# A change to a kernel

A Trainium2 kernel in raw Bass. Each change is traced through the code before it is run; then its result is given, and at the end why.

## The inputs

From the reference program:

~~~python
D_MODEL = 1024
BATCH = 1
SEQ = 512
DEPTH = 2
MEM_LEN = 256
MIX_W = D_MODEL
GROUP_W = MIX_W // 4
N_FOX_HEADS = 4
N_SB_HEADS = 4
N_MLA_HEADS = 4
N_MEM_HEADS = 4
HEAD_DIM = GROUP_W // 4
MLA_Q_RANK = 256
MLA_KV_RANK = 128
MLA_NOPE = HEAD_DIM
MLA_ROPE = 32
MLA_V = GROUP_W // N_MLA_HEADS
ROPE_THETA = 10000.0
BLOCK_Q = 128
LN_EPS = 1e-5
RMS_EPS = 1e-6
FOX_FORGET_BIAS_INIT = 3.0
DEEPNORM_ALPHA = (2 * DEPTH) ** 0.25
DEEPNORM_BETA = (8 * DEPTH) ** -0.25
SPLIT_SIZES = (GROUP_W, GROUP_W, GROUP_W, N_FOX_HEADS,
               GROUP_W, GROUP_W, GROUP_W,
               MLA_Q_RANK, MLA_KV_RANK, MLA_ROPE,
               GROUP_W,
               MIX_W)
IN_COLS = sum(SPLIT_SIZES)
GRID_W = 64
CTX_LEN = 256
HEAD_DIM_2 = 64
A_Q_HEADS = 8
A_KV_HEADS = 2
A_GROUP = A_Q_HEADS // A_KV_HEADS
A_WINDOW = 128
A_BLOCK = 128
B_HEADS = 4
NA_ROWS = 8
NA_COLS = 16
C_CHANNELS = 256
C_CONV_WIDTH = 31
A_Q_W = A_Q_HEADS * HEAD_DIM_2
A_KV_W = A_KV_HEADS * HEAD_DIM_2
def setup_inputs(seed=0):
    out = dict(first_inputs(seed))
    for name, value in second_inputs(seed + 1).items():
        if name != "x":
            out[name + "_2"] = value
    return out
def setup_inputs(seed=0):
    import zlib
    import numpy as np
    out = dict(_drawn_inputs(seed))
    spreads = {}
    factors = {'mem': 3.756,
     'ln_in_g': 2.74,
     'ln_in_b': 2.899,
     'mem_ln_g': 8.0,
     'mem_ln_b': 8.0,
     'b_forget': 64.0,
     'mla_q_norm_g': 8.0,
     'w_mla_q_up': 2.838,
     'mla_kv_norm_g': 8.0,
     'w_mem_kv': 3.435,
     'ctx_2': 200.0,
     'b_mod_2': 8.0,
     'a_sink_2': 195.213,
     'nat_bias_2': 64.0,
     'conv_b_2': 8.0,
     'conv_ln_g_2': 8.0,
     'conv_ln_b_2': 44.87,
     'c_ctx_2': 4.021}
    for name, (base, spread) in spreads.items():
        noise = np.random.default_rng([zlib.crc32(name.encode()), seed]).standard_normal(out[name].shape)
        drawn = base * np.exp(spread * noise) if base else spread * noise
        out[name] = jnp.asarray(drawn.astype(out[name].dtype))
    for name, factor in factors.items():
        out[name] = (out[name] * factor).astype(out[name].dtype)
    return out
~~~

## The kernel

This version passes the check below. Parts that the changes do not touch are left out, as marked.

~~~python
from contextlib import ExitStack
import numpy as np
import concourse.bass as bass
from concourse import mybir
F32 = mybir.dt.float32
BF16 = mybir.dt.bfloat16
I32 = mybir.dt.int32
U32 = mybir.dt.uint32
ALU = mybir.AluOpType
ACT = mybir.ActivationFunctionType
AX = mybir.AxisListType.X
P = 128
# ... lines 13 to 15 left out
NT = SEQ // P
CTX = 256
NC = CTX // P
DEPTH = 2
HEADS = 4
HD = 64
ROPE = 32
MLA_QK = HD + ROPE
# ... lines 24 to 50 left out
V_CLNG = V_CONVB + DEPTH * 2
V_CLNB = V_CLNG + DEPTH * 2
V_MQG = V_CLNB + DEPTH * 2
V_MKVG = V_MQG + DEPTH * 2
V_BF = V_MKVG + DEPTH
# ... lines 56 to 79 left out
    half = ROPE // 2
# ... lines 81 to 99 left out
def build_program(nc, a, known, banks, sem_names):
    counts, marks, places, sems = {}, {}, {}, {}
    frozen = [False]
    with ExitStack() as ctx:
        def sb(name, shape, dt=F32):
            return ctx.enter_context(nc.sbuf_tensor(name, shape, dt))
        def sem(name):
            if name not in sems:
                sems[name] = ctx.enter_context(nc.semaphore(name))
            return sems[name]
        def done(name, event=None, by=1):
            if not frozen[0]:
                counts[name] = counts.get(name, 0) + by
                marks[(name, event)] = counts[name]
            return sem(name), by
        def at(name, event=None):
            return sem(name), known.get((name, event), 1)
# ... lines 117 to 142 left out
        col = sb("col", [P, 80])
# ... lines 144 to 150 left out
        xt = kz[:, :, :].rearrange("p a b -> p (a b)").rearrange("p (r d) -> p r d", r=2)
# ... lines 152 to 206 left out
        def cst(o, n=P, rows=slice(0, P)):
# ... lines 208 to 213 left out
        def res(t):
            return hc[:, t - NT, :] if ctile(t) else h[:, t, :]
# ... lines 216 to 236 left out
        def load_slot(eng, key, src):
# ... lines 238 to 242 left out
            elif n >= RING:
                eng.wait_ge(*at(*banks.get(("last", slot_keys[n - RING]), ("job_done", None))))
# ... lines 245 to 252 left out
        def last_use(key, job):
            places[("last", key)] = ("job_done", job)
# ... lines 255 to 261 left out
        def units_of(ph):
            kind, l, part = ph
            n = NC if kind in ("ca", "cb") else NT
            return [(ph, t, hh) for t in range(n) for hh in range(HEADS)]
        def keys_of(u):
# ... lines 267 to 269 left out
            if kind in ("mem", "ca", "cb"):
                return NC
            if kind == "wa":
                return (2 if t in (0, NT - 1) else 3) + NC
            return NT + NC
# ... lines 275 to 303 left out
        def ring_col(first):
            return lambda u: col[:, first + seq[u] % UC:first + 1 + seq[u] % UC]
# ... lines 306 to 328 left out
        def s_psum(u):
            return psflat[:, slice(*score_span(u))]
        def p_sbuf(u):
            return probs[:, slice(*probs_span(u))]
# ... lines 333 to 339 left out
        def pe_t_job(pe, job, slot_key, rhs, n, last=True):
# ... lines 341 to 345 left out
            if last:
                last_use(slot_key, job)
        def pe_n_job(pe, job, slot_key, lhs, tiles, last=True):
# ... lines 349 to 355 left out
            if last:
                last_use(slot_key, job)
        def pe_scores(pe, u):
# ... lines 359 to 373 left out
            else:
# ... lines 375 to 381 left out
                parts += [(q, KC[0:KROWS, part, c * P:(c + 1) * P], w + c * P) for c in range(NC)]
# ... lines 383 to 490 left out
        MODS = 3
        def mods_at(ph, i, delay):
            kind, l = ph[0], ph[1]
            if kind not in MOD_STEPS:
                return None
            group = MODS * (4 * l + ("fox", "sb", "mla", "mem").index(kind))
            for n, step in enumerate(MOD_STEPS[kind]):
                if i - delay == step:
                    return mod_order[group + n]
            return None
        MOD_STEPS = {"fox": (0, 2, 17), "sb": (0, 2, 15), "mem": (0, 4)}
        def mod_of_tail(l):
            return mod_order[MODS * 4 * (l + 1) - 1]
        def mods_of_mla(l):
            return mod_order[MODS * (4 * l + 2):MODS * (4 * l + 3)]
        def pe_head(pe, st, t):
            kind = st[0]
            pe.wait_ge(*at("tile_ready", (st, t)))
            src = res(t) if kind == "plain" else xt[:, t % 2, :]
            for half in range(2):
                job = ("turn", st, t, half)
                b = open_job(pe, job)
                for c in range(4):
                    o = (4 * half + c) * P
                    mm = nc.tensor.transpose(ps[:, b, c * P:(c + 1) * P], src[:, o:o + P], ident)
                mm.then_inc(*done("job_done", job))
        def pe_route(pe, st, t):
            job = ("route", st, t)
            b = open_job(pe, job)
            pe.wait_ge(sem("router_landed"), 16 * (st[1] + 1))
            for k in range(KD):
                if k % 4 == 0:
                    pe.wait_ge(*emptied(("turn", st, t, k // 4)))
# ... lines 524 to 531 left out
        def mixer_tiles(l):
            return [NT + t for t in range(NC)] * (l == 0) + list(range(NT))
# ... lines 534 to 538 left out
        def pe_out(pe, st, lhs, t, slots, first, last, between=None):
            for half in range(2):
# ... lines 541 to 552 left out
                if last and half == 1:
# ... lines 554 to 593 left out
        def pe_first_block(pe, l):
# ... lines 595 to 680 left out
            for c in range(2):
                pe_n_job(pe, ("memv", l, c), w1(l, "mv", c), hcT, NC)
# ... lines 683 to 690 left out
            nxt = ("plain", l + 1) if l + 1 < DEPTH else ("pre", 0)
# ... lines 692 to 714 left out
        def pe_second_block(pe, l):
            ht = (hT, hcT)
            def q_job(c):
                pe_t_job(pe, ("aq", l, c, 0), w1(2 + l, "aq", c), hT, SEQ, last=l > 0)
# ... lines 719 to 721 left out
            def conv_in(r):
                for name in ("a", "g"):
                    for c in range(2):
                        pe_t_job(pe, (name, l, c, r), w1(2 + l, name, c), ht[r], (SEQ, CTX)[r],
                                 last=r == streams(l, "a")[-1])
# ... lines 727 to 730 left out
            pe.wait_ge(*emptied(("turn", ("pre", l), NT - 1, 1)))
            conv_in(0)
            for t in range(NT, NT + NC):
                pe_head(pe, ("pre", l), t)
            wide_jobs()
            pe.wait_ge(*emptied(("turn", ("pre", l), NT + NC - 1, 1)))
            if l == 0:
                conv_in(1)
            for r in (0, 1):
                pe_n_job(pe, ("av", l, 0, r), w1(2 + l, "av", 0), ht[r], (NT, NC)[r], last=r == 1)
            for c in range(2):
                pe_t_job(pe, ("bk", l, c, 1), w1(2 + l, "bk", c), hcT, CTX, last=False)
            for c in range(2):
                pe_n_job(pe, ("bv", l, c, 1), w1(2 + l, "bv", c), hcT, NC, last=False)
            if l == 0:
                pe_conv_stat(pe, l, 0, "cmean")
            pe_t_job(pe, ("ak", l, 0, 0), w1(2 + l, "ak", 0), hT, SEQ, last=False)
# ... lines 748 to 751 left out
            for r in streams(l, "aq"):
                for c in range(2):
                    pe_t_job(pe, ("aq", l, c, r), w1(2 + l, "aq", c), ht[r], (SEQ, CTX)[r],
                             last=r == streams(l, "aq")[-1])
# ... lines 756 to 782 left out
            for c in range(2):
                for r in streams(l, "bq"):
                    pe_t_job(pe, ("bq", l, c, r), w1(2 + l, "bq", c), ht[r], (SEQ, CTX)[r], last=r == streams(l, "bq")[-1])
# ... lines 786 to 792 left out
            pe.wait_ge(*emptied(("pv", lastu, (NC if l == 0 else NT) - 1, 1)))
            st = ("mixer", l)
            tiles = list(range(NT + NC)) if l == 0 else list(range(NT))
# ... lines 796 to 893 left out
        def pe_experts(pe, l):
# ... lines 895 to 908 left out
            def combine_last():
                e = EXPERTS - 1
                for t in range(NT):
                    if t >= 2:
                        pe.wait_ge(*at("dve_step", ("ce", (("experts", l), t - 2))))
# ... lines 914 to 995 left out
        def pe_combine_context(pe):
            pe.wait_ge(sem("y_gated"), 2)
            pe.wait_ge(*at("dve_step", ("ce", (("experts", 0), NT - 1))))
            for t in range(NC):
                for q in range(4):
                    R = slice(32 * q, 32 * q + 32)
# ... lines 1002 to 1004 left out
        def experts_act(act, l):
            rows = CAP + (CAP_C if l == 0 else 0)
            G, U, GC, UC, Y, YC = expert_banks(l)
            def modulate(e):
                act.wait_ge(*nth("xs_turned0", l, e))
                for c in range(4):
                    for r in range(2 if l == 0 else 1):
                        o, n = ((0, CAP), (CAP, CAP_C))[r]
                        ins = nc.scalar.activation(xsT[:, c, o:o + n], xs_bank(0, c, rows)[:, o:o + n],
                                                   ACT.Identity, bias=modp[:, l, 0, c, r:r + 1],
                                                   scale=modp[:, l, 1, c, r:r + 1])
# ... lines 1016 to 1049 left out
            rounds(act, body, last=EXPERTS - 2)
        def experts_dve(dve, l):
            rows = CAP + (CAP_C if l == 0 else 0)
            G, U, GC, UC, Y, YC = expert_banks(l)
            def modulate(e):
                dve.wait_ge(*nth("xs_turned1", l, e))
                for c in range(4, 8):
                    for r in range(2 if l == 0 else 1):
                        o, n = ((0, CAP), (CAP, CAP_C))[r]
                        ins = nc.vector.tensor_scalar(xsT[:, c, o:o + n],
                                                      xs_bank(1, c - 4, rows)[:, o:o + n],
                                                      modp[:, l, 1, c, r:r + 1], modp[:, l, 0, c, r:r + 1],
                                                      ALU.mult, ALU.add)
# ... lines 1063 to 1076 left out
            def gate_outputs(e):
                whole = slice(0, P)
                if l > 0 and (not is_number(e) or e > 0):
                    dve.wait_ge(*combined(l, e - 1, NT - 1))
                nc.vector.tensor_scalar(onehot[l], tokens[:, :], column(1, whole, e), column(0, whole, e), ALU.is_equal, ALU.mult)
                if l == 0:
                    nc.vector.tensor_scalar(onehot_c, tokens[:, 0:CTX], column(3, whole, e), column(2, whole, e),
                                            ALU.is_equal, ALU.mult)
                dve.wait_ge(*rows_used(l, "down", e, KD - 1))
                for half in range(2):
                    R = slice(64 * half, 64 * half + 64)
                    ins = nc.vector.tensor_tensor(y_half[l][R, :], grow[R, 0, half * 512:(half + 1) * 512], ps[R, Y, :], ALU.mult)
                ins.then_inc(sem("y_gated"), 1)
                if l == 0:
                    for q in range(4):
                        R = slice(32 * q, 32 * q + 32)
                        ins = nc.vector.tensor_tensor(y_quarter[R, :], grow[R, 1, q * 256:(q + 1) * 256],
                                                      ps[R, YC, 0:256], ALU.mult)
                    ins.then_inc(sem("y_gated"), 1)
            def add_outputs(e):
                for t in range(NT):
# ... lines 1098 to 1103 left out
                    nc.vector.tensor_tensor(h[:, t, :].rearrange("p (a n) -> p a n", a=2), h[:, t, :].rearrange("p (a n) -> p a n", a=2),
                                            ps[:, b:b + 2, :], ALU.add).then_inc(sem("added"), 1)
            def body(e):
# ... lines 1107 to 1110 left out
                nc.vector.tensor_tensor(hid, sig, ps[:, U, :], ALU.mult).then_inc(sem("hid"), 1)
                if l == 0:
                    dve.wait_ge(*nth("gated_c", l, e))
                    nc.vector.tensor_tensor(hidc, sigc, ps[:, UC, 0:256], ALU.mult).then_inc(sem("hid_c"), 1)
# ... lines 1115 to 1133 left out
                for r in range(2 if l == 0 else 1):
                    R = (slice(0, CAP), slice(CAP, rows))[r]
                    g = gates[R, e:e + 1] if is_number(e) else gates[R, bass.ds(e, 1)]
                    ins = nc.vector.scalar_tensor_tensor(ye[R, :], ye[R, :], g, grow[R, r, :], ALU.mult, ALU.mult)
                ins.then_inc(sem("ye_scaled"), 1)
            rounds(dve, body, first=1 + l, last=EXPERTS - 2)
        def experts_pool(pool, l, load_rows):
# ... lines 1141 to 1168 left out
            def body(e):
# ... lines 1170 to 1184 left out
                nc.gpsimd.indirect_dma_start(
                    out=dst, out_offset=bass.IndirectOffsetOnAxis(ap=idx_to[0:rows, 0:1], axis=0),
                    in_=ye[0:rows, :], in_offset=None, compute_op=ALU.add).then_inc(sem("scattered"), 16)
            rounds(pool, body, last=EXPERTS - 3)
# ... lines 1189 to 1193 left out
        ln_slot = {}
        def dve_norm_stats(dve, event, src):
            k = ln_slot[event] = ln_count[0] % 2
            ln_count[0] += 1
            st = col[:, 16 + 12 * k:28 + 12 * k].rearrange("p (c s) -> p c s", c=2)
            for c in range(2):
                ins = nc.vector.bn_stats(st[:, c, :], src[:, c * 512:(c + 1) * 512])
            ins.then_inc(*done("dve_step", ("st", event)))
            dve.wait_ge(*at("dve_step", ("st", event)))
            nc.vector.bn_aggr(col[:, 40 + 2 * k:42 + 2 * k],
                              col[:, 16 + 12 * k:28 + 12 * k]).then_inc(*done("variance", event))
        def dve_norm_centre(dve, event, src, dst, rows):
            mean = col[:, 40 + 2 * ln_slot[event]:41 + 2 * ln_slot[event]]
            dve.wait_ge(*at("variance", event))
            nc.vector.scalar_tensor_tensor(dst, src, mean, rows[0], ALU.subtract,
                                           ALU.mult).then_inc(*done("dve_step", ("ce", event)))
        def dve_norm_scale(dve, event, src, dst, rows=None, final=None):
            k = ln_slot[event]
            mean, rstd = col[:, 40 + 2 * k:41 + 2 * k], col[:, 44 + k:45 + k]
            dve.wait_ge(*at("rstd", event))
            if rows is not None:
                dve.wait_ge(*at("dve_step", ("ce", event)))
                ins = nc.vector.scalar_tensor_tensor(dst, dst, rstd, rows[1], ALU.mult, ALU.add)
            else:
                dve.wait_ge(*at("variance", event))
                ins = nc.vector.tensor_scalar(dst, src, mean, rstd, ALU.subtract, ALU.mult)
            ins.then_inc(*done(*(final or ("dve_step", ("b", event)))))
        def dve_norm(dve, event, src, dst, rows=None, final=None):
            dve_norm_stats(dve, event, src)
            if rows is not None:
                dve_norm_centre(dve, event, src, dst, rows)
# ... lines 1225 to 1232 stand in the diff
                                 bias=epsc(eps)).then_inc(*done("act_step", ("lv", event)))
            act.wait_ge(*at("act_step", ("lv", event)))
            nc.scalar.activation(col[:, 44 + k:45 + k], col[:, 46 + k:47 + k], ACT.Exp,
                                 scale=-0.5).then_inc(*done("rstd", event))
        def roots_table():
            nc.scalar.preload_act_table_set("natural_log_exp_and_others")
        def epsc(eps):
            return {LN_EPS: col[:, 50:51], LN_EPS_2: col[:, 51:52]}[eps]
        def rows_of(stage):
            return lnrow[:, 0, :], lnrow[:, 1, :]
        def dve_out(dve, st, t):
            kind, l = st
            for half in range(2):
                o = slice(half * 512, half * 512 + 512)
# ... lines 1247 to 1249 left out
                if kind == "first":
                    nc.vector.scalar_tensor_tensor(res(t)[:, o], res(t)[:, o], ALPHA, src, ALU.mult,
                                                   ALU.add).then_inc(*done("evac_dve", job))
# ... lines 1253 to 1258 left out
            else:
                dve.wait_ge(*at("dve_step", ("res", st, t, 1)))
        def dve_gated(dve, job, t, o, src, l):
            if job[3] == 1:
                dve.wait_ge(*at("dve_step", ("res", job[1], t, 0)))
            elif t != mixer_tiles(l)[0]:
                dve.wait_ge(*at("dve_step", ("res", job[1], mixer_tiles(l)[mixer_tiles(l).index(t) - 1], 1)))
# ... lines 1266 to 1269 left out
            nc.vector.tensor_tensor(rot_t[:, :], grow[:, r, o], src, ALU.mult).then_inc(*done("evac_dve", job))
            dve.wait_ge(*at("evac_dve", job))
            nc.vector.scalar_tensor_tensor(res(t)[:, o], res(t)[:, o], ALPHA, rot_t[:, :], ALU.mult,
                                           ALU.add).then_inc(*done("dve_step", ("res", job[1], t, job[3])))
        def rows_landed(st):
            return known.get(("rows_landed", st), 32)
        def dve_head(dve, st, t):
# ... lines 1277 to 1280 left out
            dve_norm(dve, (st, t), res(t), xt[:, t % 2, :], final=("tile_ready", (st, t)))
# ... lines 1282 to 1290 left out
        def act_head(act, st, t, root=True):
# ... lines 1292 to 1294 left out
            for half in range(1 if kind == "route" and t == NT - 1 else 2):
# ... lines 1296 to 1299 left out
                ts = slice(tl * P, (tl + 1) * P)
# ... lines 1301 to 1303 left out
                else:
# ... lines 1305 to 1308 left out
                    o = 0 if kind == "pre" else 24
                    for c in range(4):
                        cc = 4 * half + c
                        if kind == "pre":
# ... lines 1313 to 1315 left out
                        ins = nc.scalar.activation(dst, src[:, c, :], ACT.Identity, bias=modc[:, l, o + cc, r:r + 1],
                                                   scale=modc[:, l, o + 8 + cc, r:r + 1])
                ins.then_inc(*done("evac_act", job))
        def act_route(act, st, t):
# ... lines 1320 to 1322 left out
            nc.scalar.activation(aff[:, t, :], ps[:, bank_of(job), 0:EXPERTS], ACT.Exp, bias=col[:, 10 + t % 2:11 + t % 2],
                                 accum_out=col[:, 12 + t % 2:13 + t % 2]).then_inc(*done("evac_act", job))
        def act_affinities(act, st, t):
# ... lines 1326 to 1328 left out
            R = slice(32 * (t // 2), 32 * (t // 2) + EXPERTS)
            nc.scalar.activation(affT[R, (t % 2) * P:(t % 2 + 1) * P], ps[0:EXPERTS, bank_of(job), 0:P],
                                 ACT.Copy).then_inc(*done("evac_act", job))
        def dve_route(dve, st, t):
            job = ("route", st, t)
            dve.wait_ge(*at("job_done", job))
            nc.vector.tensor_reduce(col[:, 10 + t % 2:11 + t % 2], ps[:, bank_of(job), 0:EXPERTS], AX, ALU.max,
                                    negate=True).then_inc(*done("route_max", (st, t)))
            dve.wait_ge(*at("evac_act", job))
            nc.vector.reciprocal(col[:, 14 + t % 2:15 + t % 2],
                                 col[:, 12 + t % 2:13 + t % 2]).then_inc(*done("dve_step", ("rr", st, t)))
            dve.wait_ge(*at("dve_step", ("rr", st, t)))
            nc.vector.tensor_scalar(aff[:, t, :], aff[:, t, :], col[:, 14 + t % 2:15 + t % 2], None,
                                    ALU.mult).then_inc(*done("aff", (st, t)))
        def dve_head_half(dve, l):
# ... lines 1344 to 1347 left out
            for c in range(4):
                cc = 4 + c
                ins = nc.vector.tensor_scalar(h2t[:, t % 2, cc, :], src[:, c, :], modc[:, l, 24 + 8 + cc, 0:1],
                                              modc[:, l, 24 + cc, 0:1], ALU.mult, ALU.add)
            ins.then_inc(*done("evac_dve", job))
        def dve_topk(dve, l):
            G = slice(0, (3 if l == 0 else 2) * 32)
            for t in range(NT + NC if l == 0 else NT):
                dve.wait_ge(*at("evac_act", ("affT", ("route", l), t)))
            cur = affT[G, :]
            for g in range(CAP // 8):
                s = slice(8 * g, 8 * g + 8)
# ... lines 1360 to 1366 left out
        def dve_slots(dve, l):
# ... lines 1368 to 1370 left out
            nc.vector.tensor_copy(*twice(0, slice(0, 32), topv, CAP))
            nc.vector.tensor_copy(*twice(1, slice(0, 32), topi, CAP))
            nc.vector.tensor_copy(*twice(0, slice(32, 64), topv, CAP))
            ins = nc.vector.tensor_scalar(*twice(1, slice(32, 64), topi, CAP), float(GROUP), None, ALU.add)
            if l == 0:
                nc.vector.tensor_copy(*twice(0, slice(64, 96), topv, CAP_C))
                ins = nc.vector.tensor_scalar(*twice(1, slice(64, 96), topi, CAP_C), float(SEQ), None, ALU.add)
# ... lines 1378 to 1394 left out
            nc.vector.tensor_tensor(mine[1], mine[1], other[1], ALU.subtract).then_inc(*done("dve_step", ("sd", l)))
            dve.wait_ge(*at("dve_step", ("sd", l)))
            nc.vector.tensor_tensor(mine[1], mine[1], first_wins, ALU.mult).then_inc(*done("dve_step", ("sm", l)))
            dve.wait_ge(*at("dve_step", ("sm", l)))
            nc.vector.tensor_tensor(dup[:, 1, :], mine[1], other[1], ALU.add).then_inc(*done("dve_step", ("si", l)))
# ... lines 1400 to 1411 left out
        def dve_moe_out(dve, l):
            st, nx = ("experts", l), ("pre", l + 1)
            tiles = list(range(NT + NC)) if l == 0 else list(range(NT))
            last = l == DEPTH - 1
            def begin(t):
                if t == 0:
                    dve.wait_ge(sem("rows_landed"), rows_landed(st))
                dve.wait_ge(*combined(l, EXPERTS - 1, NT + NC - 1 if ctile(t) else t))
                if ctile(t):
                    dve.wait_ge(sem(f"y_landed{t}"), 16)
                    quarters = res(t).rearrange("p (a n) -> p a n", a=4)
                    nc.vector.tensor_tensor(quarters, quarters, ps[:, 2:6, (t - NT) * 256:(t - NT + 1) * 256],
                                            ALU.add).then_inc(*done("dve_step", ("sum", (st, t))))
                    dve.wait_ge(*at("dve_step", ("sum", (st, t))))
                    dve_norm_stats(dve, (st, t), res(t))
                    dve_norm_centre(dve, (st, t), res(t), res(t), rows_of(st))
                else:
                    b = sum_banks(l, t)[0]
                    total = psflat[:, b * 512:(b + 2) * 512]
                    dve_norm_stats(dve, (st, t), total)
                    dve_norm_centre(dve, (st, t), total, res(t), rows_of(st))
            def end(t):
                dve_norm_scale(dve, (st, t), res(t), res(t), rows_of(st),
                               final=("out_ready", t) if last else ("dve_step", ("b", (st, t))))
            def head_begin(t):
                dve.wait_ge(*at("dve_step", ("b", (st, t))))
# ... lines 1438 to 1454 stand in the diff
            last = l == DEPTH - 1
            act_root(act, (st, tiles[0]), LN_EPS_2)
# ... lines 1457 to 1462 stand in the diff
                    act_head(act, nx, t, root=False)
        def dve_softmax(dve, ph, scale_mix, between=None):
            us = joined(ph)
            def top(u):
                dve.wait_ge(*at("scores", u))
                if seq[u] >= UC:
                    dve.wait_ge(*at("probs", by_seq[seq[u] - UC]))
                if u[0][0] == "nb":
                    (_, l, _), t, hh = u
                    dve.wait_ge(*at("bias_ready", (l, hh)))
                    o = (7 - 2 * t) * 64
                    logits = s_psum(u)[:, 0:SEQ]
                    nc.vector.tensor_tensor(logits, logits, bias_of(hh)[:, o:o + SEQ],
                                            ALU.add).then_inc(*done("dve_step", ("nb", u)))
# ... lines 1477 to 1479 left out
                else:
                    nc.vector.tensor_reduce(rmax(u), s_psum(u), AX, ALU.max).then_inc(*done("dve_step", ("mx", u)))
                    dve.wait_ge(*at("dve_step", ("mx", u)))
                    nc.vector.tensor_scalar(nmax(u), rmax(u), sink_col(u), -1.0, ALU.max,
                                            ALU.mult).then_inc(*done("nmax", u))
            def norm(u):
                dve.wait_ge(*at("probs", u))
                total = rsum(u)
                if has_sink(u):
                    dve.wait_ge(*at("sink_exp", u))
                    nc.vector.tensor_tensor(rmax(u), rsum(u), esink(u), ALU.add).then_inc(*done("dve_step", ("su", u)))
# ... lines 1491 to 1495 left out
                nc.vector.tensor_scalar(p, p, rinv(u), None, ALU.mult).then_inc(*done("probs_normed", u))
            def leave(u):
# ... lines 1498 to 1501 left out
                if scale_mix:
                    ins = nc.vector.tensor_tensor(dst, dst, src, ALU.mult)
# ... lines 1504 to 1518 left out
        def act_softmax(act, ph):
            us = joined(ph)
            def expo(u):
# ... lines 1522 to 1526 left out
                nc.scalar.activation(p_sbuf(u), s_psum(u), ACT.Exp, bias=nmax(u),
                                     accum_out=rsum(u)).then_inc(*done("probs", u))
                if has_sink(u):
                    nc.scalar.activation(esink(u), sink_col(u), ACT.Exp, bias=nmax(u)).then_inc(*done("sink_exp", u))
# ... lines 1531 to 1549 left out
        def act_heads(act, name, l, c, r, dst, scale=1.0, heads=True):
# ... lines 1551 to 1553 left out
            for e in range(2):
                ins = nc.scalar.activation(dst[0:HD, 2 * (c % 2) + e, 0:n], ps[e * HD:(e + 1) * HD, bank_of(job), 0:n],
                                           ACT.Copy, scale=scale)
# ... lines 1557 to 1565 left out
        def dve_mod(dve, lj):
# ... lines 1567 to 1570 left out
            for r in range(2):
                o = V_BMOD + 48 * l + 4 * j
                dst = modc[:, l, 4 * j:4 * j + 4, r]
                ins = nc.vector.tensor_tensor(dst, src[:, :, r], vec[:, o:o + 4], ALU.add)
            ins.then_inc(*done("evac_dve", job))
            dve.wait_ge(*at("evac_dve", job))
            if j // 2 in (1, 4):
                nc.vector.tensor_scalar(modc[:, l, 4 * j:4 * j + 4, :], modc[:, l, 4 * j:4 * j + 4, :], 1.0, None,
                                        ALU.add).then_inc(*done("modulation", (l, j)))
# ... lines 1580 to 1586 left out
        def act_first_block(act, l):
# ... lines 1588 to 1598 left out
            nc.scalar.activation(flog[0:HEADS, :], ps[0:HEADS, b, :], ACT.Identity,
                                 bias=vec[0:HEADS, V_BF + l:V_BF + l + 1]).then_inc(*done("f_logit", l))
# ... lines 1601 to 1604 left out
            nc.scalar.activation(fls[0:HEADS, 0, :], fls[0:HEADS, 0, :], ACT.Exp, scale=-1.0).then_inc(*done("act_step", ("f1", l)))
            act.wait_ge(*at("act_step", ("f1", l)))
            nc.scalar.activation(fls[0:HEADS, 0, :], fls[0:HEADS, 0, :], ACT.Ln, bias=one_col[0:HEADS]).then_inc(*done("f_log", l))
# ... lines 1608 to 1628 left out
            for i, (job, r) in enumerate(((("kvsum", l), KVR), (("qsum", l), QR))):
                act.wait_ge(*at("job_done", job))
                nc.scalar.activation(rms[:, i, :], ps[:, bank_of(job), :], ACT.Ln, scale=1.0 / r,
                                     bias=col[:, 51:52]).then_inc(*done("evac_act", job))
                act.wait_ge(*at("evac_act", job))
                nc.scalar.activation(rms[:, i, :], rms[:, i, :], ACT.Exp, scale=-0.5).then_inc(*done("rms_inverse", job))
# ... lines 1635 to 1643 left out
            for hh in range(HEADS):
                job = ("mqu", l, hh)
                act.wait_ge(*at("job_done", job))
                nc.scalar.activation(qz[:, hh, :], ps[:, bank_of(job), :], ACT.Copy,
                                     scale=MLA_QK ** -0.5).then_inc(*done("evac_act", job))
# ... lines 1649 to 1655 left out
            for c in range(2):
                act_values(act, ("memv", l, c), v[:, 0:NC, c * P:(c + 1) * P], NC)
            act_softmax(act, ("mem", l, 0))
            st = ("first", l)
            nxt = ("plain", l + 1) if l + 1 < DEPTH else ("pre", 0)
# ... lines 1661 to 1665 left out
        one_col = col[:, 52:53]
        def act_stick(act, l):
            def softplus(n):
# ... lines 1669 to 1676 left out
                nc.scalar.activation(t, t, ACT.Exp, scale=-1.0).then_inc(*done("act_step", ("s1", l, n)))
                act.wait_ge(*at("act_step", ("s1", l, n)))
                nc.scalar.activation(t, t, ACT.Ln, bias=one_col).then_inc(*done("sb_log", (l, n)))
# ... lines 1680 to 1694 left out
        def dve_stick(dve, l):
            def softplus(n):
# ... lines 1697 to 1702 left out
                nc.vector.scalar_tensor_tensor(sp[:, hh % 2, o:o + w], ps[:, n % 4, 0:w], 0.0, sbt[:, n % 2, 0:w],
                                               ALU.max, ALU.add).then_inc(*done("softplus_raw", (l, n)))
                dve.wait_ge(*at("softplus_raw", (l, n)))
                nc.vector.tensor_tensor(sp[:, hh % 2, o:o + P], sp[:, hh % 2, o:o + P], cst(C_STRICT),
                                        ALU.mult).then_inc(*done("softplus", (l, n)))
# ... lines 1708 to 1713 left out
            def leave(p):
                job = ("sbpv", l, p)
                dve.wait_ge(*at("job_done", job))
                nc.vector.tensor_tensor(mixT[:, 2 + p, :], mixT[:, 2 + p, :], ps[:, bank_of(job), :],
                                        ALU.mult).then_inc(*done("evac_dve", job))
# ... lines 1719 to 1727 left out
        def dve_first_block(dve, l):
# ... lines 1729 to 1739 left out
            nc.vector.tensor_tensor_scan(fls[0:HEADS, 1, :], const[0:HEADS, C_ONE:C_ONE + 1].broadcast_to([HEADS, SEQ]), fls[0:HEADS, 0, :], 0.0, ALU.mult,
# ... lines 1741 to 1744 left out
            R, B = slice(HD, KROWS), slice(KROWS, P)
            def rotate(name, job, x):
                dve.wait_ge(*at("evac_act", job))
                nc.vector.tensor_tensor(rope_t[R, :], cst(C_SIN, SEQ, B), x[B], ALU.mult).then_inc(*done("dve_step", ("rs", l, name)))
                nc.vector.tensor_tensor(x[R], x[R], cst(C_COS, SEQ, R), ALU.mult).then_inc(*done("dve_step", ("rc", l, name)))
                dve.wait_ge(*at("dve_step", ("rs", l, name)))
                dve.wait_ge(*at("dve_step", ("rc", l, name)))
                nc.vector.tensor_tensor(x[R], x[R], rope_t[R, :], ALU.add).then_inc(
# ... lines 1753 to 1755 left out
            for i, (name, job) in enumerate((("kv", ("kvsum", l)), ("q", ("qsum", l)))):
                dve.wait_ge(*at("rms_inverse", job))
                if name == "kv":
                    g = vec[:, V_MKVG + l:V_MKVG + l + 1]
                    dve.wait_ge(*at("squares", (l, 2)))
                    ins = nc.vector.scalar_tensor_tensor(ckvT, ckvT, g, rms[:, i, :], ALU.mult, ALU.mult)
                else:
                    dve.wait_ge(*at("squares", (l, 1)))
                    for c in range(2):
                        g = vec[:, V_MQG + 2 * l + c:V_MQG + 2 * l + c + 1]
                        ins = nc.vector.scalar_tensor_tensor(cqT[:, c, :], cqT[:, c, :], g, rms[:, i, :], ALU.mult, ALU.mult)
# ... lines 1767 to 1775 left out
            for t in range(NT):
                dve_out(dve, st, t)
                dve_norm(dve, (st, t), res(t), res(t), rows_of(st),
                         final=("tile_ready", (nxt, t)) if nxt[0] == "plain" else None)
# ... lines 1780 to 1783 left out
        def act_conv_in(act, l):
            if l > 0:
                act.wait_ge(*at("dve_step", ("b", (("experts", l - 1), NT + NC - 1))))
# ... lines 1787 to 1794 left out
        def dve_gated_unit(dve, l, r):
            n, src = ((SEQ, hp), (CTX, hpc))[r]
            dve.wait_ge(*at("halo", (l, r)))
            for c in range(2):
# ... lines 1799 to 1801 left out
                nc.vector.tensor_tensor(x, x, g, ALU.mult).then_inc(*done("glu", (l, r, c)))
# ... lines 1803 to 1820 left out
        def dve_conv_centre(dve, l, r):
# ... lines 1822 to 1829 left out
            nc.vector.tensor_tensor(csq[:, :, 0:n], acc[:, :, 0:n], acc[:, :, 0:n], ALU.mult).then_inc(*done("conv_sq", (l, r)))
# ... lines 1831 to 1836 left out
        def act_conv_root(act, l, r):
# ... lines 1838 to 1840 left out
            nc.scalar.activation(csd[:, 0:n], ps[:, bank_of(job), 0:n], ACT.Ln, scale=1.0 / 256,
                                 bias=col[:, 51:52]).then_inc(*done("evac_act", job))
            act.wait_ge(*at("evac_act", job))
            nc.scalar.activation(csd[:, 0:n], csd[:, 0:n], ACT.Exp, scale=-0.5).then_inc(*done("conv_inverse", (l, r)))
        def act_conv_out(act, l, r):
# ... lines 1846 to 1848 left out
            for c in range(2):
                ins = nc.scalar.activation(dst[:, 6 + c, 0:n], acc[:, c, 0:n], ACT.Silu,
                                           scale=vec[:, V_CLNG + 2 * l + c:V_CLNG + 2 * l + c + 1],
                                           bias=vec[:, V_CLNB + 2 * l + c:V_CLNB + 2 * l + c + 1])
            ins.then_inc(*done("conv_out", (l, r)))
        def act_rope_in(act, l, name, c):
# ... lines 1855 to 1859 left out
            nc.scalar.activation(rt1, ps[:, bank_of(job), :], ACT.Copy,
                                 scale=HD ** -0.5 if name == "aq" else 1.0).then_inc(*done("evac_act", job))
        def dve_rope(dve, l, name, c):
            job = ("rot", l, name, c)
            dve.wait_ge(*at("job_done", job))
            nc.vector.tensor_tensor(rot_t[:, :], axial[:, SEQ:2 * SEQ], ps[:, bank_of(job), :],
                                    ALU.mult).then_inc(*done("evac_dve", job))
            nc.vector.tensor_tensor(rt1, rt1, axial[:, 0:SEQ], ALU.mult).then_inc(*done("dve_step", ("ro", l, name, c)))
# ... lines 1868 to 1968 left out
        def dve_second_block(dve, l):
# ... lines 1970 to 2002 left out
            tiles = list(range(NT + NC)) if l == 0 else list(range(NT))
            def residual(t):
                dve_out(dve, st, t)
                dve_norm(dve, (st, t), res(t), res(t), rows_of(st))
# ... lines 2007 to 2027 left out
        def _(pe):
# ... lines 2029 to 2035 left out
            for l in range(DEPTH):
                if l > 0:
                    for t in range(NT):
                        pe_head(pe, ("pre", l), t)
# ... lines 2040 to 2043 left out
        def _(act):
# ... lines 2045 to 2058 left out
            for t in (NT, NT + 1):
                act_root(act, (("pre", 0), t), LN_EPS_2)
# ... lines 2061 to 2063 left out
        def _(dve):
            nc.vector.memset(col[:, 50:51], LN_EPS)
            nc.vector.memset(col[:, 51:52], LN_EPS_2)
            nc.vector.memset(col[:, 52:53], 1.0).then_inc(*done("columns", 0))
            dve.wait_ge(*at("columns", 0))
            for st, nxt, tiles, rows in ((("ln_in", 0), ("plain", 0), range(NT), lnrow), (("mem_ln", 0), ("plain", -1), (NT, NT + 1), grow)):
                for t in tiles:
# ... lines 2071 to 2073 left out
                    dve_norm(dve, (st, t), res(t), res(t), (rows[:, 0, :], rows[:, 1, :]), final=("tile_ready", (nxt, t)))
            for l in range(DEPTH):
                dve_first_block(dve, l)
            for t in (NT, NT + 1):
                dve.wait_ge(sem("ctx_landed"), 16 * NC)
                dve_head(dve, ("pre", 0), t)
# ... lines 2080 to 2082 left out
        def _(pool):
# ... lines 2084 to 2091 left out
            HR = slice(HD, KROWS)
            for l in range(DEPTH):
# ... lines 2094 to 2096 left out
                if l == 0:
                    pool.wait_ge(*at("job_done", ("turn", ("plain", -1), NT + NC - 1, 1)))
# ... lines 2099 to 2101 left out
                for k in range(2):
                    kk = slice(4 * k, 4 * k + 4)
# ... lines 2104 to 2127 left out
                nc.gpsimd.tensor_tensor(sqT[:, 2, :], ckvT, ckvT, ALU.mult).then_inc(*done("squares", (l, 2)))
                for c in range(2):
                    pool.wait_ge(*at("evac_act", ("cq", l, c)))
                    nc.gpsimd.tensor_tensor(sqT[:, c, :], cqT[:, c, :], cqT[:, c, :], ALU.mult).then_inc(*done("squares", (l, c)))
# ... lines 2132 to 2140 left out
            for l in range(DEPTH):
                if l == 0:
# ... lines 2143 to 2145 left out
                    for t in range(NC):
# ... lines 2147 to 2150 left out
                for w in range(2):
                    chunks = slice(24 + 8 * w, 32 + 8 * w)
# ... lines 2153 to 2155 left out
                pool.wait_ge(*at("job_done", ("turn", ("pre", l), NT + NC - 1, 1)))
# ... lines 2157 to 2171 left out
                for hh in range(HEADS):
# ... lines 2173 to 2180 left out
                    nc.gpsimd.tensor_tensor(rows14, rows14, cst(C_COLMASK, 64).unsqueeze(1).broadcast_to([P, 14, 64]),
                                            ALU.add).then_inc(*done("bias_ready", (l, hh)))
                pool.wait_ge(*at("scores", (("nb", l, 0), NT - 1, HEADS - 1)))
                last = ("cb", l, 0) if l == 0 else ("nb", l, 0)
                pool.wait_ge(*at("job_done", pair_job((last, (NC if l == 0 else NT) - 1, HEADS - 1))))
                nc.gpsimd.memset(probsT_flat[:, 0:GROUP + 2 * P], 0.0).then_inc(*done("lists_zeroed", l))
                load_rows(("mixer", l), a["ln1_g_2"][l], a["ln1_b_2"][l])
                tiles = list(range(NT + NC)) if l == 0 else list(range(NT))
                for t in mixer_tiles(l):
                    st = ("route", l)
                    pool.wait_ge(*at("tile_ready", (st, t)))
                    pool.dma_start(a["x_norm"][l][t * P:(t + 1) * P, :], xt[:, t % 2, :]).then_inc(sem("x_norm_stored"), 16)
                    n_stored[0] += 16
                    marks[("x_norm_stored", st, t)] = n_stored[0]
                    nc.gpsimd.tensor_scalar(res(t), res(t), ALPHA, None, ALU.mult).then_inc(*done("residual", (l, t)))
                    if l == 0:
                        pool.wait_ge(*at("residual", (l, t)))
                        pool.dma_start(a["y_moe"][l][t * P:(t + 1) * P, :], res(t)).then_inc(sem(residual_stored(t)), 16)
# ... lines 2199 to 2202 left out
        def _(sp_):
            for t in range(NT):
                sp_.dma_start(h[:, t, :], a["x"][t * P:(t + 1) * P, :]).then_inc(sem(f"x_landed{t}"), 16)
                if t == 0:
                    sp_.dma_start(lnrow[:, 0, :], a["ln_in_g"].partition_broadcast(P)).then_inc(sem("in_rows_landed"), 16)
                    sp_.dma_start(lnrow[:, 1, :], a["ln_in_b"].partition_broadcast(P)).then_inc(sem("in_rows_landed"), 16)
                    sp_.dma_start(const[:, 0:C_COS], a["const"][:, 0:C_COS]).then_inc(sem("const_landed"), 16)
            sp_.dma_start(const[:, C_COS:C_END], a["const"][:, C_COS:C_END]).then_inc(sem("const_rest_landed"), 16)
            sp_.dma_start(grow[:, 0, :], a["mem_ln_g"].partition_broadcast(P)).then_inc(sem("mem_rows_landed"), 16)
            sp_.dma_start(grow[:, 1, :], a["mem_ln_b"].partition_broadcast(P)).then_inc(sem("mem_rows_landed"), 16)
            for t in (NT, NT + 1):
                sp_.dma_start(hc[:, t - NT, :], a["mem"][(t - NT) * P:(t - NT + 1) * P, :]).then_inc(sem(f"x_landed{t}"), 16)
            mods = iter(mod_order)
            for l in range(DEPTH):
                for item in first_block_slots(l):
                    if item == "mod":
                        for _ in range(3):
                            ml, j = next(mods)
                            for q in range(4):
                                load_slot(sp_, ("mod", ml, 4 * j + q), w_cols(a["w_mod_2"], ml, (4 * j + q) * P))
                    else:
                        load_slot(sp_, *item)
            def moe_reload():
                sp_.wait_ge(*nth("scattered", 0, EXPERTS - 2, 16))
                for t in range(NT + NC):
                    sp_.dma_start(res(t), a["y_moe"][0][t * P:(t + 1) * P, :]).then_inc(sem(f"y_landed{t}"), 16)
            for l in range(DEPTH):
                for n, item in enumerate(second_block_slots(l)):
                    load_slot(sp_, *item)
# ... lines 2232 to 2238 left out
                heads_done = at("job_done", ("pv", lastu, (NC if l == 0 else NT) - 1, 1))
# ... lines 2240 to 2242 left out
                def slot_free(s):
                    if s < RING:
                        for key in old_keys[s:s + 2]:
                            sp_.wait_ge(*at(*banks.get(("last", key), ("job_done", None))))
                    elif s == RING:
                        sp_.wait_ge(*at("job_done", ("out", ("mixer", l), mixer_tiles(l)[-1], 1)))
                    elif s == 2 * KD:
                        sp_.wait_ge(*heads_done)
                        if l == 0:
                            sp_.wait_ge(*at("job_done", ("out", ("mixer", l), NT + NC - 1, 1)))
                    elif s == EXPERT_SLOTS - 4:
                        sp_.wait_ge(*at("job_done", ("route", ("route", l), mixer_tiles(l)[-1])))
                    elif s == EXPERT_SLOTS - 2:
                        sp_.wait_ge(*at_last_store(l))
                    elif s == TURNED:
                        sp_.wait_ge(*at("job_done", ("bq", l, 1, streams(l, "bq")[-1])))
                    elif s == HC:
                        if l == 0:
                            sp_.wait_ge(*residual_out("residual_stored_c"))
                        else:
                            sp_.wait_ge(*at("tile_ready", (("pre", l), NT + NC - 1)))
                    elif s == WORK:
                        sp_.wait_ge(*heads_done)
                    elif s == H:
                        sp_.wait_ge(*residual_out("residual_stored_a"))
                    elif s == H + 2:
                        sp_.wait_ge(*residual_out("residual_stored_b"))
                def load(m, e, odd, ks, first=False):
                    base_e = settled(sp_, e - m)
                    w = (a["w_gate_2"], a["w_up_2"], a["w_down_2"])[m]
                    name = ("gate", "up", "down")[m]
                    for k in ks:
                        s = slot_of(l, m, odd, k)
                        if first:
                            slot_free(s)
                        else:
                            sp_.wait_ge(*rows_used(l, name, e - (2 if taken_twice(l, m, k) else 1), k + 1))
                        rows = slice(k * P, (k + 2) * P)
# ... lines 2281 to 2284 left out
                        sp_.dma_start(pairs[s // 2], src).then_inc(sem(f"slot{s}"), 16)
# ... lines 2286 to 2290 left out
                if l == 0:
                    load(1, 1, 1, (0, 2), first=True)
                    load(1, 0, 0, (0,), first=True)
                    sp_.wait_ge(*nth("gathered", 0, 0, 16))
# ... lines 2295 to 2301 left out
                    if more_after(e):
                        load(1, e + 1, 1 - odd, (4, 6) if l == 0 else (0, 2, 4, 6))
                    if more_after(e, 2) and l == 0:
                        load(1, e + 2, odd, (0, 2))
                    if l == 0 and more_after(e, 3):
                        load(0, e + 3, 1 - odd, (0, 2, 4, 6))
                    if l > 0 and more_after(e, 2) and (not is_number(e) or e > 0):
                        load(0, e + 2, odd, (0, 2, 4, 6))
                    if more_after(e):
                        load(2, e + 1, 1 - odd, (0, 2, 4, 6))
                pairs_of_rounds(sp_, body, last=EXPERTS - 4)
                if l == 0:
                    moe_reload()
# ... lines 2315 to 2324 stand in the diff
    const, axial = shape_constants()
    out = {"const": const, "axial": axial, "tokens": np.tile(np.arange(SEQ, dtype=np.float32), (P, 1))}
    for k in ("ln_in_g", "ln_in_b", "mem_ln_g", "mem_ln_b", "w_in", "w_mla_q_up", "w_mla_kv_up", "w_mem_kv", "w_out",
              "ln_g", "ln_b", "w_mod_2", "w_in_2", "w_out_2", "ln1_g_2", "ln1_b_2", "w_router_2", "w_gate_2", "w_up_2",
              "w_down_2", "ln2_g_2", "ln2_b_2"):
        out[k] = f[k]
    out["x"], out["mem"], out["ctx_2"] = f["x"][0], f["mem"][0], f["ctx_2"][0]
    vec = np.zeros((P, V_END), np.float32)
    vec[:, V_BMOD:V_CONVW] = f["b_mod_2"].reshape(DEPTH * 48, P).T
    vec[:, V_CONVW:V_CONVB] = f["conv_w_2"].reshape(DEPTH, TAPS, 2, P).transpose(3, 0, 2, 1).reshape(P, -1)
    vec[:, V_CONVB:V_CLNG] = f["conv_b_2"].reshape(DEPTH * 2, P).T
    vec[:, V_CLNG:V_CLNB] = f["conv_ln_g_2"].reshape(DEPTH * 2, P).T
    vec[:, V_CLNB:V_MQG] = f["conv_ln_b_2"].reshape(DEPTH * 2, P).T
# ... lines 2338 to 2367 left out
~~~

## The check

Each version is built for the chip and then run in the instruction-level simulator with its race detector on. The run must end, and the outputs must be finite and agree with the reference within bounds. A version can fail by a data race, a semaphore race, a deadlock, NaN or inf, wrong values, a read of memory that it has not written, or a refusal by the build. The simulator fills memory that was never written with NaN and refuses most reads of bytes that still belong to an earlier tile.

## Change 1, to the kernel above

~~~diff
--- before.py
+++ after.py
@@ -1225,8 +1225,9 @@
             dve_norm_scale(dve, event, src, dst, rows, final)
         ln_count = [0]
         ln_count_act = [0]
+        ln_slot_act = {}
         def act_root(act, event, eps):
-            k = ln_count_act[0] % 2
+            k = ln_slot_act[event] = ln_count_act[0] % 2
             ln_count_act[0] += 1
             act.wait_ge(*at("variance", event))
             nc.scalar.activation(col[:, 46 + k:47 + k], col[:, 41 + 2 * k:42 + 2 * k], ACT.Ln,
@@ -1438,17 +1439,37 @@
                 dve_norm_stats(dve, (nx, t), res(t))
             def head_end(t):
                 dve_head_free(dve, nx, t)
-                dve_norm_scale(dve, (nx, t), res(t), xt[:, t % 2, :], final=("tile_ready", (nx, t)))
+                k = ln_slot[(nx, t)]
+                dve.wait_ge(*at("rstd", (nx, t)))
+                nc.vector.scalar_tensor_tensor(col[:, 54 + k:55 + k], col[:, 40 + 2 * k:41 + 2 * k], -1.0, col[:, 44 + k:45 + k],
+                                               ALU.mult, ALU.mult).then_inc(*done("dve_step", ("nm", (nx, t))))
+            def halves_end(t):
+                k = ln_slot[(st, t)]
+                dve.wait_ge(*at("rstd", (st, t)))
+                dve.wait_ge(*at("dve_step", ("ce", (st, t))))
+                for half in range(2):
+                    o = slice(half * 512, half * 512 + 512)
+                    nc.vector.scalar_tensor_tensor(res(t)[:, o], res(t)[:, o], col[:, 44 + k:45 + k], rows_of(st)[1][:, o],
+                                                   ALU.mult, ALU.add).then_inc(*done("out_ready", (t, half)))
             begin(tiles[0])
             for n, t in enumerate(tiles):
                 if last and n + 1 < len(tiles):
                     begin(tiles[n + 1])
-                end(t)
+                if last and n + 1 == len(tiles):
+                    halves_end(t)
+                else:
+                    end(t)
                 if not last:
                     head_begin(t)
                     if n + 1 < len(tiles):
                         begin(tiles[n + 1])
                     head_end(t)
+        def act_normalise(act, nx, t):
+            k = ln_slot_act[(nx, t)]
+            act.wait_ge(*at("dve_step", ("nm", (nx, t))))
+            act.wait_ge(*at("rstd", (nx, t)))
+            nc.scalar.activation(xt[:, t % 2, :], res(t), ACT.Identity, bias=col[:, 54 + k:55 + k],
+                                 scale=col[:, 44 + k:45 + k]).then_inc(*done("tile_ready", (nx, t)))
         def act_moe_out(act, l):
             st, nx = ("experts", l), ("pre", l + 1)
             tiles = list(range(NT + NC)) if l == 0 else list(range(NT))
@@ -1457,6 +1478,7 @@
             for n, t in enumerate(tiles):
                 if not last:
                     act_root(act, (nx, t), LN_EPS_2)
+                    act_normalise(act, nx, t)
                 if n + 1 < len(tiles):
                     act_root(act, (st, tiles[n + 1]), LN_EPS_2)
                 if not last and not ctile(t):
@@ -2315,10 +2337,15 @@
                 for s in range(0, RING, 2):
                     slot_uses[s] += EXPERTS // 2
                 slot_keys.extend(("moe_end", l, s) for s in range(RING))
-            for t in range(NT):
+            for t in range(NT - 1):
                 sp_.wait_ge(*at("out_ready", t))
                 sp_.dma_start(a["out"][t * P:(t + 1) * P, :], h[:, t, :]).then_inc(sem("out_stored"), 16)
-            sp_.wait_ge(sem("out_stored"), 16 * NT)
+            t = NT - 1
+            for half in range(2):
+                o = slice(half * 512, half * 512 + 512)
+                sp_.wait_ge(*at("out_ready", (t, half)))
+                sp_.dma_start(a["out"][t * P:(t + 1) * P, o], h[:, t, o]).then_inc(sem("out_stored"), 16)
+            sp_.wait_ge(sem("out_stored"), 16 * (NT + 1))
     return marks, places, list(sems)
 def program_inputs(inputs):
     f = {k: np.ascontiguousarray(np.asarray(x)) for k, x in inputs.items()}
~~~

### Trace

1. The diff in order.
   - `act_root`: records `ln_slot_act[event]`; the slot value itself is unchanged.
   - `head_end` (DVE): no longer writes `xt`. It now writes `col[:, 54 + k]` = mean * -1 * rstd and increments `dve_step` with event ("nm", ...).
   - `halves_end` (DVE): the last tile of the last layer is scaled in two halves of 512 columns, each incrementing `out_ready` under (t, half).
   - `act_normalise` (ACT): writes `xt[:, t % 2, :]` from `res(t)` with scale `col[44+k]` and bias `col[54+k]`, and increments `tile_ready`.
   - `act_moe_out`: calls it after `act_root(act, (nx, t), ...)`.
   - Output stores: tiles 0 to 2 whole, tile 3 in two halves; the final wait becomes 16 * (NT + 1).

2. Slots. Does ACT's k agree with DVE's? For l = 0 DVE counts (st,t0), (nx,t0), (st,t1), (nx,t1), and so on: `begin` then `head_begin` alternate. ACT runs `act_root` for (st,t0), then (nx,t0), (st,t1), in the same order. Before the change `act_root` already read the variance at `41 + 2k` and wrote rstd at `44 + k` by its own counter, matching `ln_slot`. Relative to a start parity of 0, every st event has k = 0 and every nx event k = 1. The new dict stores the same number, so the slots agree.

3. Column 54 + k. Is it overwritten while ACT still reads it? For nx events at that parity it is column 55 each time. The write for t1 follows `dve.wait_ge(*at("rstd", (nx, t)))` for t1. That rstd comes from ACT after `act_normalise` of t0 in ACT's program, and ScalarE is a strict FIFO by the Trainium skill's TensorE page. The rstd column 45 is rewritten by ACT only behind `act_root`'s wait on its own `act_step` event ("lv", ...), which comes after ACT's read of it in `act_normalise`, and the DVE read in "nm" of t0 precedes the variance of t1. The reuse is ordered. The other owners of columns 53 to 79 (`ring_col`) are in left-out lines.

4. Buffer `xt`. Is the earlier reader of the slot still waited for? `dve_head_free(dve, nx, t)` stays in front of the "nm" instruction on DVE, and ACT waits for "nm". The free condition therefore reaches ACT through that wait. The read of `res(t)` is ordered too: `head_begin` waits for ("b", (st, t)) on DVE before "nm". Operands are SBUF [128, 1024] with [128, 1] scale and bias, legal for ACTIVATE.

5. Could ACT and DVE wait in a ring over "nm"? DVE: `end(t)`, `head_begin(t)`, `begin(t+1)`, `head_end(t)`. ACT: root (nx,t), normalise t, root (st,t+1). `begin(t+1)` needs no rstd of (st,t+1); `end(t+1)` comes after `head_end(t)`. No ring there.

6. Semaphore `tile_ready`: who increments it, and how are its wait values formed? `done` does `counts[name] = counts.get(name, 0) + by` and `marks[(name, event)] = counts[name]`. The count is keyed by name alone, in the order in which the code is built. `at` returns `known.get((name, event), 1)`. That numbering is right if the runtime increments follow the build order; where they do not, a wait may count increments that come only after it. In the kernel before the change, the printed increments of `tile_ready` are all DVE's: `dve_head`, the `ln_in` and `mem_ln` norms, the first block and `head_end`.

7. After the change ACT increments it too, from `act_moe_out` at l = 0: `tiles` is NT + NC = 4 + 2 = 6, so six events (("pre", 1), t). The engine functions stand in the order `_(pe)`, `_(act)`, `_(dve)`, `_(pool)`, `_(sp_)`. ACT's body is built before DVE's, so its six events take marks 1 to 6, and DVE's first event takes 7.

8. Run with those numbers. DVE's opening norms have `final=("tile_ready", (nxt, t))`:
   - ("plain", 0), tiles 0 to 3: marks 7, 8, 9, 10;
   - ("plain", -1), tiles 4 and 5: marks 11, 12.
   At run time these six are the first increments, so the semaphore goes 1 to 6. Their destinations are `res(t)`, and they need DMA loads and ACT's roots, not PE.

9. PE's first head for ("plain", 0), tile 0 executes `pe.wait_ge(*at("tile_ready", (st, t)))` with value 7. Does a seventh increment arrive without PE? DVE's next printed one is in `dve_first_block(dve, 0)`: `dve_out(dve, st, t)` and then `dve_norm(..., final=("tile_ready", (nxt, t)))`. Before it DVE needs first-block PE results; for instance the rotation waits on `evac_act` of a PE job, and `dve_out` adds a PE output. Those jobs take their operands from the transposes that `pe_head` makes. ACT's six increments come only in the l = 0 MoE tail, later still. The semaphore rests at 6 against a wait of 7.

10. Does a different build order rescue it? If DVE's marks came first, its early waits would be right, but ACT's six events would be numbered after every DVE event, including layer 1's route tiles. PE's wait in `pe_head(pe, ("pre", l), t)` for l = 1 would then need increments that follow it. That stalls too. `frozen` does not help either: a skipped mark falls back to a wait value of 1, and the extra increments still arrive.

11. A semaphore race was considered as the first symptom. DVE's earlier increments would already have raised the count, and ("pre", 1) waits of 1 to 6 would be met too early. Those points are reached only after the first block, and step 9 stops before it.

12. Output stores. `out_ready` is incremented by DVE only: tiles 0, 1, 2, then (3, 0) and (3, 1), marks 1 to 5 in program order, and SP waits for each in that order. Five stores at 16 give 80 = 16 * (4 + 1). `halves_end` waits for rstd and "ce", as `dve_norm_scale` does. This part closes.

13. Forecast: the slot columns, `xt` and the stores hold. The shared name `tile_ready` gives DVE's first event a wait value of 7 when only six increments can come. PE should stop on its first tile and DVE behind it, on every schedule. A deadlock is met first.

Verdict before the run: it deadlocks (chance of passing: 4 in 100).

### Result

The version deadlocked.

~~~text
DeadlockException: Deadlock detected!
simulate(): machine quiescent with 53 timeline(s) still parked — deadlock:
  core 0 I-12045: parked on SemWait { wait: SyncWait { sync_type: semaphore, id: 198, ant_name: Some("rstd"), wait_mode: sem_ge_imm, wait_value: Some(2), wait_reg: None }, receive_overhead_ns: 11 }
  core 0 I-16400: parked on SemWait { wait: SyncWait { sync_type: semaphore, id: 139, ant_name: Some("job_done"), wait_mode: sem_ge_imm, wait_value: Some(16), wait_reg: None }, receive_overhead_ns: 35 }
  core 0 I-16823: parked on SemWait { wait: SyncWait { sync_type: semaphore, id: 139, ant_name: Some("job_done"), wait_mode: sem_ge_imm, wait_value: Some(9), wait_reg: None }, receive_overhead_ns: 0 }
  core 0 I-55: parked on SemWait { wait: SyncWait { sync_type: semaphore, id: 138, ant_name: Some("tile_ready"), wait_mode: sem_ge_imm, wait_value: Some(7), wait_reg: None }, receive_overhead_ns: 29 }
[cut]
~~~

## Trying a fix

Steps 7 and 9 found it: I-55 waits for `tile_ready` at 7. The `rstd` wait for 2 suggests DVE likely stops at its second norm, before six increments. ACT's events need their own semaphore; `at` redirects every waiter, the `HC` wait included. The message is cut.

~~~diff
--- before.py
+++ after.py
@@ -114,4 +114,6 @@
             return sem(name), by
         def at(name, event=None):
+            if name == "tile_ready" and ("tile_normed", event) in known:
+                name = "tile_normed"
             return sem(name), known.get((name, event), 1)
         def emptied(job):
@@ -1470,5 +1472,5 @@
             act.wait_ge(*at("rstd", (nx, t)))
             nc.scalar.activation(xt[:, t % 2, :], res(t), ACT.Identity, bias=col[:, 54 + k:55 + k],
-                                 scale=col[:, 44 + k:45 + k]).then_inc(*done("tile_ready", (nx, t)))
+                                 scale=col[:, 44 + k:45 + k]).then_inc(*done("tile_normed", (nx, t)))
         def act_moe_out(act, l):
             st, nx = ("experts", l), ("pre", l + 1)
~~~

`tile_ready` is again counted by DVE alone, so its first event has mark 1 and PE can start. `tile_normed` is counted by ACT alone, marks 1 to 6 in ACT's order, and `pe_head` and the `HC` load wait on it. One more semaphore is taken, and columns 54 and 55 may have an owner in left-out lines; the first run stopped before the tail could show that. A pass is the likelier result. Chance of passing: 82 in 100.

The patched version passed the check.

The run confirms the numbering: with `tile_normed` counted by ACT alone, the stall is gone and the tail runs clean in the simulator; the patched version was not run on a chip. It cures the fault and gives up no part of the change; the patch's price is one semaphore. The readers in view are `pe_head` and the `HC` load. That DVE stopped at its second norm rests on the order of ACT's opening roots, which is in left-out lines.

## Why change 1 failed

The deciding rule comes from the code: `done` numbers events per name in build order, so a counted wait holds where every increment up to its mark can come without the wait having passed, and every other increment of the name is ordered after those or after the wait. PE's first wait counted ACT's six events, which come only after it. Before the change DVE alone, in the printed lines, raised the name, and one engine's program order kept build order and run order alike. A chip would hang too, since the wait value is in the program (not run).

The trace in hindsight. The cause was reached; step 7 decided it. Step 8 is false: "At run time these six are the first increments, so the semaphore goes 1 to 6". With a wait for `rstd` at 2 still parked, at most one root had come, so at most one of the six norms can have scaled. Step 9's "The semaphore rests at 6" then falls with it, and step 13's "only six increments can come" is too many for this run. The stall is earlier than traced: DVE's opening tiles wait for ACT's second root, which likely waits for PE in left-out lines, so step 8's "not PE" is likely false too.

The early waits of step 11 were not reached in the failing run; the patched version removes them too. Its pass settles the doubts of steps 2 to 5 and 12 for the simulator only.

To carry over. When a change adds an increment on another engine, or moves one there, while wait values are numbered per name in build order, list every engine that increments that name and compare build order with run order. Where they differ, ask of each wait whether the increments that it counts can come before it passes, and whether the others are ordered after those or after the wait; check every reader of the moved event as well.
